# A change to a kernel

A Trainium2 kernel in Tile. Each change is traced through the code before it is run; then its result is given, and at the end why.

## The inputs

From the reference program:

~~~python
D_MODEL = 1024
BATCH = 1
SEQ = 2048
DEPTH = 1
N_MIXERS = 2
MEM_LEN = 256
GDN_HEADS = 8
GDN_HEAD_DIM = D_MODEL // GDN_HEADS
GDN_WIDTH = GDN_HEADS * GDN_HEAD_DIM
CONV_WIDTH = 4
CHUNK = 64
DIFF_HEADS = 8
DIFF_HEAD_DIM = D_MODEL // (2 * DIFF_HEADS)
DIFF_WIDTH = 2 * DIFF_HEADS * DIFF_HEAD_DIM
Q_BLOCK = 128
MEM_HEADS = 4
MEM_HEAD_DIM = 128
MEM_WIDTH = MEM_HEADS * MEM_HEAD_DIM
D_FF = 4 * D_MODEL
ALPHA = (2.0 * DEPTH) ** 0.25
BETA_INIT = (8.0 * DEPTH) ** -0.25
LN_EPS = 1e-5
RMS_EPS = 1e-6
GDN_IN = 4 * GDN_WIDTH + 2 * GDN_HEADS + MEM_WIDTH
DIFF_IN = 3 * DIFF_WIDTH + MEM_WIDTH
GDN_CAT = GDN_WIDTH + MEM_WIDTH
DIFF_CAT = DIFF_WIDTH + MEM_WIDTH
kernel_name = 'hybrid_gdn_diffattn_memxattn_deepnorm'
_drawn_inputs = setup_inputs
def setup_inputs(seed: int = 0) -> dict:
    key = jax.random.key(seed)
    ks = iter(jax.random.split(key, 40))
    nrm = lambda shape, s: jax.random.normal(next(ks), shape, jnp.float32) * s
    gain = lambda n: 1.0 + nrm((n,), 0.02)
    bias = lambda n: nrm((n,), 0.02)
    d = D_MODEL
    inp = {}
    inp['x'] = nrm((BATCH, SEQ, d), 1.0)
    inp['mem'] = nrm((BATCH, MEM_LEN, d), 1.0)
    inp['mem_ln_g'] = gain(d)
    inp['mem_ln_b'] = bias(d)
    inp['w_mem_kv'] = nrm((d, 2 * MEM_WIDTH), d ** -0.5)
    inp['l0_w_in'] = nrm((d, GDN_IN), d ** -0.5)
    inp['l0_conv_w'] = nrm((CONV_WIDTH, 3 * GDN_WIDTH), CONV_WIDTH ** -0.5)
    inp['l0_a_log'] = jnp.log(jax.random.uniform(next(ks), (GDN_HEADS,), jnp.float32, 1.0, 16.0))
    dt = jnp.exp(jax.random.uniform(next(ks), (GDN_HEADS,), jnp.float32, math.log(1e-3), math.log(1e-1)))
    inp['l0_dt_bias'] = dt + jnp.log(-jnp.expm1(-dt))
    inp['l0_gate_norm_w'] = gain(GDN_HEAD_DIM)
    inp['l0_w_out'] = nrm((GDN_CAT, d), GDN_CAT ** -0.5 * BETA_INIT)
    inp['l0_ln1_g'] = gain(d)
    inp['l0_ln1_b'] = bias(d)
    inp['l0_w_ff1'] = nrm((d, D_FF), d ** -0.5)
    inp['l0_w_ff2'] = nrm((D_FF, d), D_FF ** -0.5 * BETA_INIT)
    inp['l0_ln2_g'] = gain(d)
    inp['l0_ln2_b'] = bias(d)
    inp['l1_w_in'] = nrm((d, DIFF_IN), d ** -0.5)
    inp['l1_lambda_q1'] = nrm((DIFF_HEAD_DIM,), 0.1)
    inp['l1_lambda_k1'] = nrm((DIFF_HEAD_DIM,), 0.1)
    inp['l1_lambda_q2'] = nrm((DIFF_HEAD_DIM,), 0.1)
    inp['l1_lambda_k2'] = nrm((DIFF_HEAD_DIM,), 0.1)
    inp['l1_subln_w'] = gain(2 * DIFF_HEAD_DIM)
    inp['l1_w_out'] = nrm((DIFF_CAT, d), DIFF_CAT ** -0.5 * BETA_INIT)
    inp['l1_ln1_g'] = gain(d)
    inp['l1_ln1_b'] = bias(d)
    inp['l1_w_ff1'] = nrm((d, D_FF), d ** -0.5)
    inp['l1_w_ff2'] = nrm((D_FF, d), D_FF ** -0.5 * BETA_INIT)
    inp['l1_ln2_g'] = gain(d)
    inp['l1_ln2_b'] = bias(d)
    return inp
def setup_inputs(seed=0):
    import zlib
    import numpy as np
    out = dict(_drawn_inputs(seed))
    spreads = {}
    factors = {'mem_ln_g': 8.0,
     'mem_ln_b': 29.39,
     'l0_gate_norm_w': 26.736,
     'l0_ln1_g': 2.709,
     'l0_ln1_b': 2.8,
     'l0_ln2_g': 8.084,
     'l0_ln2_b': 8.148}
    for name, (base, spread) in spreads.items():
        noise = np.random.default_rng([zlib.crc32(name.encode()), seed]).standard_normal(out[name].shape)
        drawn = base * np.exp(spread * noise) if base else spread * noise
        out[name] = __import__('jax').numpy.asarray(drawn.astype(out[name].dtype))
    for name, factor in factors.items():
        out[name] = (out[name] * factor).astype(out[name].dtype)
    return out
~~~

## The kernel

This version passes the check below. Parts that the changes do not touch are left out, as marked.

~~~python
from contextlib import ExitStack
import concourse.bass as bass
import concourse.tile as tile
from concourse import mybir
from concourse._compat import with_exitstack
from concourse.masks import make_identity
F32 = mybir.dt.float32
F32R = mybir.dt.float32r
AF = mybir.ActivationFunctionType
ALU = mybir.AluOpType
AX = mybir.AxisListType
P = 128
TB = 512
NC = TB // P
D = 1024
KT = D // P
H = 8
MH = 4
# ... lines 19 to 23 left out
QO, KO, VO, ZO, AO, MO = 0, 1024, 2048, 3072, 4096, 4112
# ... lines 25 to 40 left out
        self.held = False
# ... lines 42 to 47 left out
class Ref:
    def __init__(self, buf, shape, steps=(), keys=None, p0=0, off=0, dims=None):
        self.buf, self.shape, self.steps, self.keys, self.p0 = buf, tuple(shape), steps, keys, p0
# ... lines 51 to 59 left out
    def __getitem__(self, idx):
        ix = idx if isinstance(idx, tuple) else (idx,)
        shape, off, dims = [], self.off, []
        for i, n in enumerate(self.shape):
# ... lines 64 to 67 left out
            if i and self.dims is not None:
# ... lines 69 to 71 left out
                elif isinstance(ix[i], slice):
                    lo, _, st = ix[i].indices(n)
# ... lines 74 to 140 left out
    def bitcast(self, dt):
        return self._with(self.shape, self.off, self.dims, "bitcast", (dt,), {})
    def part(self, *keys):
        return Ref(self.buf, self.shape, self.steps, frozenset(keys), self.p0, self.off, self.dims)
# ... lines 145 to 169 left out
class Recorder:
    def __init__(self, nc, tc):
        self.nc, self.tc, self.ops, self.shift, self.gate, self.base, self.join = nc, tc, [], 0, None, 0, []
# ... lines 173 to 175 left out
    def buf(self, pool, shape, dtype, tag, bufs, name):
        b = Buf(pool, shape, dtype, tag, bufs, name)
        self.tags.setdefault((pool.name, tag), []).append(b)
        dims, stride = [], 1
        for n in reversed(shape[1:]):
            dims.insert(0, (n, stride))
            stride *= n
        return Ref(b, shape, dims=dims if pool.name != "dr" else None)
    def add(self, eng, fn, name, args, kw):
# ... lines 185 to 275 left out
    def issue(self):
# ... lines 277 to 291 left out
        def ahead(b):
# ... lines 293 to 301 left out
        def place(o):
            for b in o.bufs:
                if not b.held:
                    if len(slots[b.key]) <= ahead(b):
                        wait[b.key].append(o)
# ... lines 307 to 312 left out
        def again(k):
            if wait[k]:
                w, wait[k] = sorted(set(wait[k]), key=lambda q: q.i), []
# ... lines 316 to 414 left out
):
    nc = tc.nc
    S = x.shape[1]
    NB = S // TB
    xtd = xt.rearrange("(k p) s -> p k s", p=P)
# ... lines 420 to 427 left out
    dr = ctx.enter_context(tc.tile_pool(name="dr", bufs=2, space=bass.MemoryType.DRAM))
# ... lines 429 to 431 left out
    def slot(name, tag="s0", dt=F32, shape=(P, TB)):
        return rec.buf(sp, shape, dt, tag, BUFS[tag], name)
    def small(name, shape, bufs=3, dt=F32):
        return rec.buf(sm, shape, dt, name, bufs, name)
    def bank(name, tag):
        return rec.buf(ps, (P, TB), F32, tag, PBUFS[tag], name)
# ... lines 438 to 463 left out
    rec = Recorder(nc, tc)
    BN_DIM = nc.vector.BN_STATS_DIM
    nc = rec
    def spot(*key):
        rec.base = PLACE.get(key, 0)
# ... lines 469 to 491 left out
    def split(src, hi, lo, eng=None):
        nc.scalar.copy(out=hi, in_=src)
        (eng or nc.vector).tensor_tensor(out=lo, in0=src, in1=hi.bitcast(F32), op=ALU.subtract)
    def pair():
        t = rec.buf(wp, (P, 2 * 1024), F32R, "whl", NW, "whl")
        return t, t[:, :1024].part(*range(KT)), t[:, 1024:].part(*range(100, 100 + KT))
    def hilo(src, eng=None):
        t, hi, lo = pair()
# ... lines 500 to 502 left out
        hi, lo = hi.rearrange("p (k f) -> p k f", k=KT), lo.rearrange("p (k f) -> p k f", k=KT)
        return [hi[:, k].part(k) for k in range(KT)], [lo[:, k].part(100 + k) for k in range(KT)]
    def mm3(o, lh, ll, rh, rl, start, stop, **kw):
        nc.tensor.matmul(o, lh, rh, start=start, stop=False, **kw)
        nc.tensor.matmul(o, lh, rl, start=False, stop=False, **kw)
        nc.tensor.matmul(o, ll, rh, start=False, stop=stop, **kw)
# ... lines 509 to 512 left out
    wsc = [rec.buf(dr, (P, 2 * 1024), F32, "wsc%d" % u, 1, "wsc") for u in range(4 * H + MH)]
    def load_in(b, u):
        if b == 0:
            rt = rec.buf(wp, (P, 1024), F32, "wraw", NR, "wraw")
            nc.sync.dma_start(out=rt, in_=w_in[u])
            t, hi, lo = hilo(rt)
            nc.sync.dma_start(out=wsc[u], in_=t.bitcast(F32))
        else:
            t, hi, lo = pair()
            nc.sync.dma_start(out=t.bitcast(F32), in_=wsc[u])
        return as_cols(hi, lo)
# ... lines 524 to 526 left out
        hi, lo = hilo(rt)[1:]
# ... lines 528 to 564 left out
    def tok_tile(name):
        return rec.buf(tp, (P, D), F32, "tok", 8, name)
    def T_tiles():
        return [[rec.buf(tp, (P, 2, TB), F32R, "tt", 8, "T%d" % i) for _ in range(KT // 2)] for i in range(2)]
    def T_of(T, i, k):
        return T[i][k // 2][:, k % 2]
# ... lines 571 to 573 left out
    def split_in_place(hi, lo, src):
        raw = lo.bitcast(F32)
        nc.sync.dma_start(out=raw, in_=src)
        nc.scalar.copy(out=hi, in_=raw)
        nc.vector.tensor_tensor(out=lo, in0=raw, in1=hi.bitcast(F32), op=ALU.subtract)
# ... lines 579 to 605 left out
        rec.shift = -400
        w = load_cols(w_mem_k, h)
        rec.shift = 0
# ... lines 609 to 614 left out
    def memory_values():
        av = [bank("amv", "acc") for _ in range(2)]
        for kk in range(4):
            w = load_rows(w_mem_v, kk, 0)
            for m in range(2):
                for j in range(2):
                    k = kk * 2 + j
                    mm3(av[m], mx[kk][:, 0, j, m * P:(m + 1) * P], mx[kk][:, 1, j, m * P:(m + 1) * P],
                        w[0][:, j], w[1][:, j], k == 0, k == KT - 1)
        for m in range(2):
            st = [slot("mst", "th", F32R) for _ in range(2)]
            split(av[m], *st)
            for i in range(2):
                c = (2 + i) * M + m * P
                nc.sync.dma_start(out=mscr[:, :, c:c + P].rearrange("h p e -> p h e"),
                                  in_=st[i].bitcast(F32).rearrange("p (h e) -> p h e", h=MH))
    def gate_rows(a, xs, ks):
        rec.join = [q for x in xs for q, w, *_ in x.buf.log if w and q.eng == "SP"]
        rec.shift -= 9999
        for k, x in zip(ks, xs):
            q = slice(32 * (k % 4), 32 * (k % 4) + 32)
            nc.tensor.matmul(a[q], abw[:, k], x, start=k < 4, stop=k >= 4)
        rec.shift += 9999
        rec.join = []
    def gates(b, a):
        ab = slot("ab", "th")
        nc.scalar.copy(out=ab, in_=a)
        pab = bank("pab", "m")
# ... lines 643 to 645 left out
        for c in range(NC):
            nc.vector.tensor_reduce(out=pv[:, :, c], in_=pab[:, c * P:(c + 1) * P].rearrange("p (j f) -> p f j", j=4)[:, :16],
                                    op=ALU.add, axis=AX.X)
# ... lines 649 to 656 left out
        nc.vector.tensor_tensor(out=y, in0=pv[:, 0:H], in1=dtb.unsqueeze(2).to_broadcast(sh), op=ALU.add)
        eb = small("geb", sh, 1)
        nc.scalar.activation(eb, pv[:, H:2 * H], AF.Exp, scale=-1.0)
        t = small("gt", sh, 1)
        nc.vector.scalar_tensor_tensor(out=t, in0=y, scalar=-1.0, in1=y, op0=ALU.mult, op1=ALU.max)
        e = small("ge", sh, 1)
        nc.scalar.activation(e, t, AF.Exp, scale=-1.0)
# ... lines 664 to 667 left out
        nc.vector.tensor_tensor(out=s, in0=e, in1=d, op=ALU.mult)
        z = small("gz", sh, 1)
        nc.vector.tensor_tensor(out=z, in0=s, in1=s, op=ALU.mult)
        p = small("gp", sh, 1)
        nc.vector.tensor_scalar_mul(p, z, 1.0 / 17.0)
        for q in (15.0, 13.0, 11.0, 9.0, 7.0, 5.0, 3.0):
            nc.vector.scalar_tensor_tensor(out=p, in0=p, scalar=1.0 / q, in1=z, op0=ALU.add, op1=ALU.mult)
        nc.vector.scalar_tensor_tensor(out=p, in0=p, scalar=1.0, in1=s, op0=ALU.add, op1=ALU.mult)
        r = small("gr", sh, 1)
        nc.vector.tensor_scalar_max(r, y, 0.0)
        nc.vector.scalar_tensor_tensor(out=p, in0=p, scalar=2.0, in1=r, op0=ALU.mult, op1=ALU.add)
        g = small("gg", sh, 1)
        nc.vector.tensor_tensor(out=g, in0=p, in1=nea.unsqueeze(2).to_broadcast(sh), op=ALU.mult)
        pg = bank("pg", "m")
# ... lines 682 to 684 left out
        G = {}
# ... lines 686 to 696 left out
        nc.scalar.activation(G["el"].rearrange("p h c -> p (h c)"), pg[:, 32:64], AF.Exp)
        eg = small("eg", sh, 1)
        nc.scalar.activation(eg, gc, AF.Exp)
        G["neg"] = small("neg", sh, 2)
        nc.vector.tensor_scalar_mul(G["neg"], eg, -1.0)
        nc.vector.tensor_scalar_add(eb, eb, 1.0)
        G["beta"] = small("beta", sh, 2)
        nc.vector.reciprocal(G["beta"], eb)
        G["betah"] = small("betah", sh, 2)
        nc.vector.tensor_scalar_mul(G["betah"], G["beta"], 0.5)
        pt = bank("pgt", "m")
        nc.tensor.transpose(pt[:96, :P], g3.rearrange("p j h c -> p (j h c)"), ident)
        gct = small("gct", [32, P], 1)
        nc.vector.tensor_copy(gct, pt[:32, :P])
        scr = rec.buf(dr, (32, P), F32, "scr", 2, "scr")
        nc.sync.dma_start(out=scr, in_=gct)
        G["scr"] = scr
# ... lines 714 to 719 stand in the diff
        th = slot("th", "th")
        nc.scalar.activation(th, a, AF.Tanh, scale=0.5)
        nc.vector.scalar_tensor_tensor(out=c, in0=th, scalar=1.0, in1=a, op0=ALU.add, op1=ALU.mult)
        return c
    def dense(b, h, T, G, w0=None):
        res = {}
        for nm, o in (("q", QO), ("k", KO), ("v", VO)):
            w = w0 if w0 and nm == "q" else load_in(b, o // P + h)
            a = bank("a" + nm, "acc")
            project(a, w, T)
            c = slot("c" + nm, "d")
            th = slot("th", "th")
            if True:
                gi = o // P + h
                raw = rec.buf(tp, (P, TB + 3 + 56), F32, "raw", 2, "raw")
                nc.scalar.copy(out=raw[:, 3:TB + 3], in_=a)
                nc.gpsimd.tensor_copy(raw[:, 0:3], halo[:, gi].part(gi))
                if b < NB - 1:
                    nc.gpsimd.tensor_copy(halo[:, gi].part(gi), raw[:, TB:TB + 3])
                nc.scalar.activation(c, a, AF.Copy, scale=cw[:, 72 + gi:73 + gi])
                for j in range(3):
                    nc.vector.scalar_tensor_tensor(out=c, in0=raw[:, j:j + TB], scalar=cw[:, j * 24 + gi:j * 24 + gi + 1],
                                                   in1=c, op0=ALU.mult, op1=ALU.add)
                nc.scalar.activation(th, c, AF.Tanh, scale=0.5)
                nc.vector.scalar_tensor_tensor(out=c, in0=th, scalar=1.0, in1=c, op0=ALU.add, op1=ALU.mult)
            res[nm] = c
            if nm in "qk" and (b, h) not in PLAIN:
                if "kq" not in res:
                    res["kq"] = [rec.buf(tp, (P, 2, TB), F32R, "kq%d" % u, 1, "kq") for u in range(2)]
                i = "kq".index(nm)
# ... lines 750 to 752 left out
        kd = res["kd"] = slot("kd", "s0")
        for n, nm in enumerate("kq"):
            pt = bank("pt" + nm, par)
# ... lines 756 to 761 left out
            if nm == "k":
                for c in range(NC - (b == NB - 1)):
                    nc.scalar.activation(kd[:, c * P:(c + 1) * P], pt[:, c * P:(c + 1) * P], AF.Copy,
                                         scale=G["ekd"][:, h, c:c + 1])
# ... lines 766 to 771 left out
        nc.gpsimd.tensor_tensor(out=res["vbs"], in0=G["betah"][:, h], in1=rk, op=ALU.mult)
        bh = res["bh"] = small("bh", [P, NC])
        nc.gpsimd.tensor_tensor(out=bh, in0=G["beta"][:, h], in1=rk, op=ALU.mult)
        nc.gpsimd.tensor_tensor(out=bh, in0=bh, in1=rk, op=ALU.mult)
        res["nbe"] = small("nbe", [P, NC], 4)
        nc.gpsimd.tensor_tensor(out=res["nbe"], in0=bh, in1=G["neg"][:, h], op=ALU.mult)
        return res
    def invert(L, par):
        Lq = small("Lq", [P, NC, 32], 2)
        for q in range(4):
            r = slice(32 * q, 32 * q + 32)
            nc.scalar.copy(out=Lq[r], in_=L[r, :, 32 * q:32 * q + 32])
# ... lines 784 to 786 left out
        for p in range(2):
            rows = slice(64 * p + 32, 64 * p + 64)
# ... lines 789 to 796 left out
        nc.vector.scalar_tensor_tensor(out=Lc, in0=Lf[:, 16:32], scalar=half[:, 1:2], in1=Lc,
                                       op0=ALU.mult, op1=ALU.add)
        Xc = small("Xc", [P, 16, NC], 2)
        nc.vector.tensor_copy(Xc, i16.unsqueeze(2).to_broadcast([P, 16, NC]))
        B = small("Bc", [P, 16, NC], 2)
        for j in range(15):
            w = j + 1
            nc.vector.stream_shuffle(B[:, :w], Xc[:, :w], [j] * 16 + [16 + j] * 16)
            nc.vector.tensor_tensor(out=B[:, :w], in0=B[:, :w],
                                    in1=Lc[:, j:j + 1].to_broadcast([P, w, NC]), op=ALU.mult)
            nc.vector.tensor_tensor(out=Xc[:, :w], in0=Xc[:, :w], in1=B[:, :w], op=ALU.subtract)
# ... lines 808 to 867 left out
        nc.scalar.copy(out=Y3[:32, :, 32:64], in_=N3[:32])
# ... lines 869 to 872 left out
        nc.scalar.copy(out=YP[64:].part(0), in_=Y3[64:, 0:2, 64:])
# ... lines 874 to 876 left out
        nc.scalar.copy(out=Q.rearrange("p (c f) -> p c f", c=2), in_=pq)
# ... lines 878 to 889 left out
    def gdn_a(b, h, r, G):
# ... lines 891 to 917 left out
        for c0 in range(0, NC, 2):
# ... lines 919 to 929 left out
            nc.vector.tensor_tensor(out=at3[:, c0:c0 + 2], in0=pkq[:, :, 1], in1=at3[:, c0:c0 + 2], op=ALU.mult)
        Y3 = invert(dl3, par)
        pv = trans(v3, "ptv")
        vb = slot("vb", "s0")
        vb3 = v4(vb)
        for c in range(NC):
            nc.scalar.activation(vb3[:, c], pv[:, c], AF.Copy, scale=vbs[:, c:c + 1])
        qd = slot("qd", "s0")
        used = slice(0 if b else P, TB)
        nc.scalar.activation(qd[:, used], gb[:, used], AF.Exp)
        nc.vector.tensor_tensor(out=qd[:, used], in0=qd[:, used], in1=q[:, used], op=ALU.mult)
        qd3 = v4(qd)
        return dict(k3=k3, kd3=kd3, vb3=vb3, at3=at3, qd3=qd3, Y3=Y3, nbe=r["nbe"], e4=r["e4"])
    def gdn_b(b, h, A, G, z, cat):
        k3, kd3, vb3, at3, qd3, Y3, nbe, e4 = (
            A[n] for n in ("k3", "kd3", "vb3", "at3", "qd3", "Y3", "nbe", "e4"))
        sc = lambda n, c: G[n][:, h, c:c + 1]
        Sh = state[h]
        po = v4(bank("po", "pb"))
        for c in range(NC):
            pc = bank("pc", "pb")
            begun, more = b > 0 or c > 0, b < NB - 1 or c < NC - 1
            R = vb3[:, c]
            if begun:
# ... lines 954 to 956 left out
                nc.vector.scalar_tensor_tensor(out=R, in0=pc[:, 0:P], scalar=nbe[:, c:c + 1], in1=vb3[:, c],
                                               op0=ALU.mult, op1=ALU.add)
            nc.tensor.matmul(pc[:, P:2 * P], Y3[:, c], R, start=True, stop=True)
            vt = small("vt", [P, P], 2)
            nc.scalar.copy(out=vt, in_=pc[:, P:2 * P])
# ... lines 962 to 964 left out
            if more and begun:
                nc.vector.scalar_tensor_tensor(out=Sh, in0=Sh, scalar=sc("el", c), in1=pc[:, 2 * P:3 * P],
                                               op0=ALU.mult, op1=ALU.add)
            elif more:
# ... lines 969 to 972 left out
        nc.gpsimd.tensor_tensor(out=m4, in0=m4, in1=e4, op=ALU.add)
        ro = small("ro", [P, NC])
        nc.gpsimd.tensor_tensor(out=ro, in0=m4, in1=mhalf, op=ALU.pow)
        on = slot("on", "on")
        on3 = v4(on)
        for c in range(NC):
            nc.scalar.activation(on3[:, c], po[:, c], AF.Copy, scale=ro[:, c:c + 1])
        pt = bank("pto", "pb")
        for c in range(NC):
            nc.tensor.transpose(pt[:, c * P:(c + 1) * P], on3[:, c], ident)
        nc.vector.scalar_tensor_tensor(out=cat, in0=pt, scalar=gnwh, in1=z, op0=ALU.mult, op1=ALU.mult)
    def mem_proj(b, h, T):
        w = load_in(b, 4 * H + h)
        a = bank("amq", "acc")
        project(a, w, T)
        mq, mkv = (rec.buf(tp, (P, 2, TB), F32R, "tok", 8, n) for n in ("mq", "mkv"))
# ... lines 989 to 991 left out
    def mem_attn(h, mq, mkv, cat):
        scale = P ** -0.5
        t = tok_tile("pr")
        pr = [t[:, j * TB:(j + 1) * TB].rearrange("p (t m) -> p t m", t=2).part(j) for j in range(2)]
        for j in range(2):
            sps = bank("sps", MB).rearrange("p (t m) -> p t m", t=2)
            for t in range(2):
                c = 2 * j + t
                mm3(sps[:, t], mq[:, 0, c * P:(c + 1) * P], mq[:, 1, c * P:(c + 1) * P], mkv[:, 0, :M], mkv[:, 0, M:], True, True)
# ... lines 1001 to 1003 left out
            nc.vector.tensor_scalar_mul(nm, mx, -scale)
            su = small("su", [P, 2])
            for t in range(2):
                nc.scalar.activation(pr[j][:, t], sps[:, t], AF.Exp, bias=nm[:, t:t + 1], scale=scale,
                                     accum_out=su[:, t:t + 1])
            rc = small("rc", [P, 2])
            nc.vector.reciprocal(rc, su)
            for t in range(2):
                nc.scalar.activation(pr[j][:, t], pr[j][:, t], AF.Copy, scale=rc[:, t:t + 1])
        pm = [rec.buf(tp, (P, 2, TB), F32R, "tok", 8, "pm") for m in range(2)]
        for m in range(2):
            pT = bank("pmT", MB)
            for c in range(NC):
                nc.tensor.transpose(pT[:, c * P:(c + 1) * P], pr[c // 2][:, c % 2, m * P:(m + 1) * P], ident)
            split(pT, pm[m][:, 0], pm[m][:, 1])
        po = bank("pmo", MB)
        for m in range(2):
            mm3(po, mkv[:, 1, m * P:(m + 1) * P], mkv[:, 1, M + m * P:M + (m + 1) * P], pm[m][:, 0], pm[m][:, 1], m == 0, m == 1)
        nc.vector.tensor_copy(cat, po)
    MB = "m"
    PLAIN = {(1, 5), (1, 6), (1, 7), (3, 7)}
# ... lines 1025 to 1031 stand in the diff
             ("S4", "B22", "A", True, (0, 1)))
    HU = FF // 512
    NP = FF // 256
    tsc = {(u, i): rec.buf(dr, (P, 1024), F32, "tsc%d%s" % (u, i), 1, "tsc")
           for u in range(HU) for i in ("T1", "T2", "T3", "T4")}
    xsc = {}
    def sub(o, x, y, op=ALU.subtract):
        nc.vector.tensor_tensor(out=o, in0=x, in1=y, op=op)
    def quad_sums(B, src, dst, j):
        c = slice(j * TB, (j + 1) * TB)
        for n in range(4):
            nc.sync.dma_start(out=B[n], in_=src[n // 2, n % 2][:, c])
        for i, o, x, y in (("T1", 0, 1, 0), ("T3", 1, 3, 1), ("T2", 3, 3, 0), ("T4", 2, 2, 3)):
            sub(B[o], B[x], B[y])
            nc.sync.dma_start(out=dst[i][:, c].part(j), in_=B[o])
    def keep_sums(u, j):
        quad_sums([slot("wq", "d") for _ in range(4)],
                  {(h, n): w_ff2[u + HU * h, n] for h in range(2) for n in range(2)},
                  {i: tsc[u, i] for i in ("T1", "T2", "T3", "T4")}, j)
    OK = ((0, 1, 2, 3, 8, 9), (4, 5, 6, 7, 10, 11))
    OU = ((0, 1, 4), (2, 3, 5))
    wos = {(u, i): rec.buf(dr, (P, 1024), F32, "wos%d%s" % (u, i), 1, "wos")
           for u in range(3) for i in ("T1", "T2", "T3", "T4")}
    xo, Xd = {}, {}
    LATE = (7, 11)
    def keep_out_sums(u, j):
        B = [t[:, n * TB:(n + 1) * TB].part(n) for t in
             (rec.buf(wp, (P, 1024), F32, "wraw", NR, "wq") for _ in range(2)) for n in range(2)]
        quad_sums(B, {(h, n): w_out[OU[h][u], n] for h in range(2) for n in range(2)},
                  {i: wos[u, i] for i in ("T1", "T2", "T3", "T4")}, j)
    EARLY = 3
    wfs = {(p, n): rec.buf(dr, (P, 2 * 1024), F32, "wfs%d%d" % (p, n), 1, "wfs") for p in range(EARLY) for n in range(4)}
# ... lines 1064 to 1067 left out
    def keep_ff(p):
        r0, r1 = raw_ff(p), raw_ff(p + NP)
        (a11, a12), (a21, a22) = ([r[:, i * TB:(i + 1) * TB].part(i) for i in range(2)] for r in (r0, r1))
        w = {}
        def place(n, i, src):
            if n not in w:
                w[n] = [rec.buf(tp, (P, 1024), F32R, "tok", 8, "wk") for _ in range(2)]
            split(src, *(t[:, i * TB:(i + 1) * TB].part(i) for t in w[n]))
        def store(n, half=2):
            for u in range(2):
                nc.sync.dma_start(out=wfs[p, n][:, u * 1024:u * 1024 + half * TB].part(u),
                                  in_=w[n][u][:, :half * TB].bitcast(F32))
        place(0, 0, a11)
        place(0, 1, a12)
        store(0)
        place(1, 1, a22)
        sub(a22, a21, a22, ALU.add)
        sub(a21, a11, a21)
        sub(a11, a22, a11)
        place(1, 0, a11)
        store(1)
        sub(a12, a12, a11)
        place(2, 0, a22)
        place(2, 1, a12)
        store(2)
        place(3, 0, a21)
        store(3, 1)
    def cat_tile():
        t = tok_tile("cat")
        return [t[:, n * TB:(n + 1) * TB].part(n) for n in range(2)]
    def deliver(i, k, c, x):
        h = int(k in OK[1])
        n = OK[h].index(k)
# ... lines 1101 to 1106 left out
        if i == 0:
            keep(("A11", "A12")[h], c)
        elif h == 0:
            fetch("A11", x)
            sub(x, x, c)
            keep("S3", x)
        else:
            keep("A22", c)
            y, z = cat_tile()
            fetch("S3", x)
            fetch("A11", y)
            fetch("A12", z)
            sub(x, c, x)
            if k in (6, 7):
                Xd[k] = slot("xh", "d", F32R), slot("xl", "s0", F32R)
                split(x, *Xd[k])
            else:
                keep("S2", x)
            sub(y, y, x, ALU.add)
# ... lines 1126 to 1128 left out
        rec.gate = None
    def halves(tag, n, dt=F32R):
        for _ in range(n):
# ... lines 1132 to 1135 left out
        for _ in range(n):
# ... lines 1137 to 1143 left out
    def second_half(ys, T0d, B, between):
# ... lines 1145 to 1154 left out
        K2 = range(KT // 2)
# ... lines 1156 to 1187 left out
    def ff1(s, ys, T0d, B):
        for n, _, _, _, _ in SEVEN:
# ... lines 1190 to 1216 left out
        def rest(p):
# ... lines 1218 to 1227 left out
            else:
                r0, r1 = raw(p), raw(p + NP)
                a11, a12 = (r0[:, c].part(i) for i, c in enumerate((K0, K1)))
                a21, a22 = (r1[:, c].part(i) for i, c in enumerate((K0, K1)))
# ... lines 1232 to 1278 left out
            keep("A11", p, c00)
            product(a, w["S4"], "B22", True, True)
            nc.scalar.activation(c01, a, AF.Relu)
            nc.scalar.activation(c01, c01, AF.Square)
            s1, s2 = (rec.buf(tp, (P, TB + 3 + 56), F32, "raw", 2, "hs")[:, :TB] for _ in range(2))
            sub(s1, c01, c11, ALU.add)
            keep("S1", p, s1)
            sub(c01, c00, c01)
            keep("S3", p, c01)
            sub(s2, s1, c00)
            keep("S2", p, s2)
            sub(c10, c10, s2)
            keep("S4", p, c10)
        second_half(ys, T0d, B, lambda: [begin(p) for p in range(early)])
        for p in range(NP):
            spot(s, p, "F")
            rest(p)
            spot(None)
# ... lines 1297 to 1299 left out
    def ff2(s, x1d):
        ys = [tok_tile("y") for _ in range(2 * NC)]
        fresh = [[True, True] for _ in range(2 * NC)]
        gb = []
        def tokens(ts):
            for t in ts:
                nc.sync.dma_start(out=ys[t], in_=x1d[t])
        n1 = {}
        def rows1(ts):
            for i, v in enumerate((ln1_g, ln1_b)):
                for nh in range(2):
                    c = slice(nh * TB, (nh + 1) * TB)
                    if (i, nh) not in n1:
                        n1[i, nh] = slot("ln1", "iv")
                        nc.sync.dma_start(out=n1[i, nh], in_=v[c].partition_broadcast(P))
                    for t in ts:
                        yh = ys[t][:, c].part(nh)
                        nc.vector.tensor_tensor(out=yh, in0=yh, in1=n1[i, nh], op=(ALU.mult, ALU.add)[i])
        def affine(v, tag):
            t = rec.buf(tp, (P, D), F32, tag, 1, "l2" + tag)
            nc.sync.dma_start(out=t, in_=v.partition_broadcast(P))
            gb.append(t)
        def add(t, nh, a):
            yh = ys[t][:, nh * 512:(nh + 1) * 512].part(nh)
            nc.vector.scalar_tensor_tensor(out=yh, in0=yh, scalar=ALPHA if fresh[t][nh] else 1.0, in1=a,
                                           op0=ALU.mult, op1=ALU.add)
            fresh[t][nh] = False
        def norm2(t):
            layer_norm(ys[t], gb[0], gb[1], od[2 * s * NC + t])
        def xpart(n, u, last):
            src = xsc[n][:, 2 * u:2 * u + 2].part(2 * u, 2 * u + 1)
            if not last:
                hi, lo = (rec.buf(tp, (P, 2, TB), F32R, "tt", 8, "X%d" % i) for i in range(2))
                split_in_place(hi, lo, src)
                return [(hi[:, j], lo[:, j]) for j in range(2)]
            r = []
            for j in range(2):
                hi, lo = slot("xh", "d", F32R), slot("xl", "s0", F32R)
                split_in_place(hi, lo, xsc[n][:, 2 * u + j].part(2 * u + j))
                r.append((hi, lo))
            return r
        def wpart(n, u):
            if n in ("T1", "T2", "T3", "T4"):
                t, hi, lo = pair()
                split_in_place(hi, lo, tsc[u, n])
                return hi.rearrange("p (k f) -> p k f", k=2), lo.rearrange("p (k f) -> p k f", k=2)
            return load_rows(w_ff2, u + HU * (n[1] == "2"), int(n[2]) - 1)
        banks, pe_op = {}, [None, None]
        tags = {"A": ("ga0", "ga1", "pb", "pb"), "B": ("acc", "acc", "acc", "m")}
        tags["C"] = tags["B"]
        for n, (xn, wn, bn, on, (th, nh)) in enumerate(SEVEN):
            if not on:
                banks[bn] = [bank("f2" + bn, g) for g in tags[bn]]
            last = n == len(SEVEN) - 1
            LT = (4 if 2 * s + 2 >= NB else 3) if last else 0
            xs, ws = {}, {}
            def part(u, t):
                if u not in xs:
                    if last:
                        rec.gate = pe_op[1]
                    xs[u] = xpart(xn, u, last)
                    rec.gate = None
                    ws[u] = wpart(wn, u)
                for j in range(2):
                    h, l = xs[u][j]
                    mm3(banks[bn][t], h[:, t * P:(t + 1) * P], l[:, t * P:(t + 1) * P], ws[u][0][:, j], ws[u][1][:, j],
                        u == 0 and j == 0 and not on, u == HU - 1 and j == 1, skip_group_check=on)
            for u in range(HU - LT):
                rec.gate = pe_op[0]
                if n < 2 and u > 3:
                    tokens((4 * n + u - 4,))
                if n < 2 and u > 3:
# ... lines 1372 to 1377 stand in the diff
                    pe_op[0] = rec.ops[-1]
                    if n == 5 and u == 1:
                        pe_op[1] = rec.ops[-1]
                    if u == HU - 1:
                        add(NC * th + t, nh, banks[bn][t])
                if last and u < 4:
                    next_block(2 * s + 2, u)
                    if u == 3:
                        next_block(2 * s + 2, 4)
            if last:
                for t in range(NC):
                    for u in range(HU - LT, HU):
                        part(u, t)
                    rec.shift = -40 if t == NC - 1 else 0
                    add(NC * th + t, nh, banks[bn][t])
                    norm2(t)
# ... lines 1394 to 1400 stand in the diff
            nc.sync.dma_start(out=raw[i * KT:(i + 1) * KT].part(i), in_=v.rearrange("(k p) -> k p", p=P))
        pt = bank("pln", "m")
        nc.tensor.transpose(pt[:, :4 * KT], raw, ident[:4 * KT, :4 * KT])
        nc.vector.tensor_copy(lnc, pt[:, :4 * KT])
    def first_tokens():
        a = bank("warm", "m")
        for _ in range(10):
            nc.tensor.matmul(a[:, :P], ones, ones, start=True, stop=True)
        T, xs = T_tiles(), []
        rt = rec.buf(wp, (P, KT, P), F32, "wraw", NR, "wraw")
        wt, hi, lo = pair()
        hi, lo = hi.rearrange("p (k f) -> p k f", k=KT), lo.rearrange("p (k f) -> p k f", k=KT)
        for k in range(KT):
            if k % 2 == 0:
                xj = tok_tile("xj").rearrange("p (k f) -> p k f", k=2)
            if k in W0K:
                w = slice(k, W0K[k])
                kw = range(k, W0K[k])
                nc.sync.dma_start(out=rt[:, w].part(*kw), in_=w_in[0].rearrange("p (k f) -> p k f", k=KT)[:, w])
                split(rt[:, w].part(*kw), hi[:, w].part(*kw), lo[:, w].part(*(100 + i for i in kw)))
            xk = xj[:, k % 2].part(k % 2)
            nc.sync.dma_start(out=xk, in_=xtd[:, k, 0:TB])
            split(xk, T_of(T, 0, k), T_of(T, 1, k))
            xs.append(xk)
        nc.sync.dma_start(out=abw[:, :, :16], in_=w_ab.rearrange("p (k f) -> p k f", k=KT))
        ahead["ab"] = bank("aab", "acc")
        gate_rows(ahead["ab"], xs, range(KT))
        nc.sync.dma_start(out=wsc[0], in_=wt.bitcast(F32))
        return T, ([hi[:, k].part(k) for k in range(KT)], [lo[:, k].part(100 + k) for k in range(KT)])
    ahead = {}
    def next_block(b, step):
        if b >= NB:
            return
        if step < 4:
            if step == 0:
                ahead["T"], ahead["x"], ahead["ab"] = T_tiles(), [], bank("aab", "acc")
            k = 2 * step
            c = slice(b * TB, (b + 1) * TB)
            if b % 2:
                xj = rec.buf(wp, (P, 1024), F32, "wraw", NR, "xj").rearrange("p (k f) -> p k f", k=2)
                nc.sync.dma_start(out=xj, in_=xtd[:, k:k + 2, c])
                split(xj, *(t[step] for t in ahead["T"]))
                ahead["x"] += [xj[:, j] for j in range(2)]
                batch = 4
            else:
                for j in range(2):
                    xj = slot("xj", "s0")
                    nc.sync.dma_start(out=xj, in_=xtd[:, k + j, c])
                    split(xj, *(T_of(ahead["T"], i, k + j).part(j) for i in range(2)))
                    ahead["x"].append(xj)
                batch = KT
            n = len(ahead["x"])
# ... lines 1453 to 1459 stand in the diff
        r, A, z = {}, {}, {}
        for t in range(H + 2):
            spot(b, t, "B")
            if t >= 2:
                c = cat_tile()
                gdn_b(b, t - 2, A.pop(t - 2), G, z.pop(t - 2), c[0])
                deliver(i, t - 2, *c)
            spot(b, t, "A")
            if 1 <= t <= H:
                A[t - 1] = gdn_a(b, t - 1, r.pop(t - 1), G)
            spot(b, t, "D")
            if t < H:
                r[t] = dense(b, t, T, G, None if t else w0)
            spot(b, t, "Z")
# ... lines 1474 to 1481 stand in the diff
            spot(b, t, "Y")
            if b == 0 and t >= MEMORY:
                memory(t - MEMORY)
            spot(b, t, "K")
            if b == 1 and t in KEEP_FF:
                rec.shift = 100
                rec.gate = rec.ops[-1]
                keep_ff(KEEP_FF[t])
                rec.shift, rec.gate = 0, None
            spot(b, t, "O")
            if b == 1 and 1 <= t <= 6:
                rec.gate = None
                keep_out_sums((t - 1) // 2, (t - 1) % 2)
                rec.gate = None
        spot(None)
    OUT = (("A11", "B11", "E", (), False), ("A12", "B21", "F", (), False), ("S2", "T2", "A", ((1, 0),), False),
           ("S3", "T3", "C", ((1, 1),), False), ("S1", "T1", "A", ((1, 1),), True), ("S4", "B22", "A", ((0, 1),), True),
           ("A22", "T4", "C", ((1, 0),), True))
# ... lines 1500 to 1502 left out
    def out_seven(s, x1d, T0d):
        ys = [tok_tile("y") for _ in range(2 * NC)]
        fresh = [[True, True] for _ in range(2 * NC)]
        E, F = [], []
        def add(t, nh, a):
            yh = ys[t][:, nh * 512:(nh + 1) * 512].part(nh)
            nc.vector.scalar_tensor_tensor(out=yh, in0=yh, scalar=ALPHA if fresh[t][nh] else 1.0, in1=a,
                                           op0=ALU.mult, op1=ALU.add)
            fresh[t][nh] = False
        def operand(n, name, u):
            if name == "S2" and u == 1:
                return [Xd[6], Xd[7]]
            if not XH[n][u]:
                x = []
                for j in range(2):
                    k = 2 * u + j
                    hi = slot("xh", "d" if n % 2 or k < 5 else "on", F32R)
                    lo = slot("xl", "s0" if n == 5 else "s0", F32R)
                    split_in_place(hi, lo, xo[name][:, k].part(k))
                    x.append((hi, lo))
                return x
            hi, lo = (rec.buf(tp, (P, 2, TB), F32R, g, 8 if g == "tt" else 1, "X%d" % i) for i, g in enumerate(XH[n][u]))
            split_in_place(hi, lo, xo[name][:, 2 * u:2 * u + 2].part(2 * u, 2 * u + 1))
            return [(hi[:, j], lo[:, j]) for j in range(2)]
        def weights(name, u):
            if name[0] == "T":
                t, hi, lo = pair()
                split_in_place(hi, lo, wos[u, name])
                return hi.rearrange("p (k f) -> p k f", k=2), lo.rearrange("p (k f) -> p k f", k=2)
            return load_rows(w_out, OU[int(name[1]) - 1][u], int(name[2]) - 1)
        banks, xs, ws, held = {}, {}, {}, {}
        at = {"A": ("acc", "acc", "acc", "m"), "C": ("pb", "pb", "ga0", "ga1")}
        def part(n, t, u, first, last):
            xn, wn, bn, outs, on = OUT[n]
            if (n, u) not in xs:
                rec.gate = held.get(GATE.get(n))
                spot(s, n, u, "X")
                xs[n, u] = operand(n, xn, u)
                spot(s, n, u, "W")
                ws[n, u] = weights(wn, u)
                spot(None)
                rec.gate = None
            x, w = xs[n, u], ws[n, u]
            if (bn, t) not in banks:
                banks[bn, t] = bank("ao", at[bn][t] if bn in at else "acc")
            a = banks[bn, t]
            for j in range(2):
                h, l = x[j]
                mm3(a, h[:, t * P:(t + 1) * P], l[:, t * P:(t + 1) * P], w[0][:, j], w[1][:, j],
                    first and j == 0 and not on, last and j == 1, skip_group_check=on)
            held.setdefault((n, t), rec.ops[-1])
            if not last:
                return
            if bn == "E":
                E.append(slot("e", "d"))
                nc.scalar.copy(out=E[t], in_=a)
            if bn == "F":
                F.append(slot("f", "s0"))
                sub(F[t], a, E[t], ALU.add)
            for th, nh in outs:
                add(NC * th + t, nh, a)
# ... lines 1564 to 1574 left out
        T = T_tiles()
        def first(t):
            spot(s, t, "n")
            standardize(ys[t], x1d[t])
            spot(None)
            if t % 2:
                keep_T(ys, T, T0d, t // 2)
        def rows(th):
            rec.gate = held[GATE["y", th]]
            for t in range(NC):
                nc.sync.dma_start(out=ys[NC * th + t], in_=xd[2 * s * NC + NC * th + t])
            rec.gate = None
        def sums(th):
            for t in range(NC):
                if not th:
                    add(t, 0, F[t])
                for nh in range(1 - th, 2):
                    add(NC * th + t, nh, E[t])
# ... lines 1593 to 1600 left out
        rec.shift = 100
        sums(1)
        rec.shift = 0
        wide(4, (1,))
        rec.shift = 100
        sums(0)
        rec.shift = 0
# ... lines 1608 to 1610 left out
        return ys[NC:], T
    def keep_T(ys, T, T0d, tp):
        c = slice(tp * 2 * P, (tp + 1) * 2 * P)
        for k in range(0, KT, 2):
            pt = bank("pt", ("acc", "m")[k // 2 % 2])
# ... lines 1616 to 1619 left out
            st = slot("st", "th")
            for j in range(2):
                affine_T(st[:, 2 * j * P:2 * (j + 1) * P], pt[:, 2 * j * P:2 * (j + 1) * P], k + j)
            hi, lo = (T[i][k // 2][:, :, c].part(tp) for i in range(2))
            split(st.rearrange("p (k f) -> p k f", k=2), hi, lo)
            nc.sync.dma_start(out=T0d[:, k:k + 2, c].part((k // 2, tp)), in_=st.rearrange("p (k f) -> p k f", k=2))
    for s in range(NB // 2):
        x1d = [rec.buf(dr, (P, D), F32, "x1d%d" % t, 1, "x1d") for t in range(2 * NC)]
        T0d = rec.buf(dr, (P, KT, TB), F32, "T0d", 1, "T0d")
        for n in ("A11", "A12", "A22", "S1", "S2", "S3", "S4"):
            xo[n] = rec.buf(dr, (P, 6, TB), F32, "xo" + n, 1, "xo")
        inv = inverse_tiles()
        for i in range(2):
            b = 2 * s + i
            if b == 0:
                T, w0 = first_tokens()
                columns()
                G = gates(b, ahead["ab"])
            else:
                T, w0, G = ahead["T"], ahead["w0"], ahead["G"]
            mixer(b, T, w0, G)
            if i == 0:
                for k in range(5):
                    next_block(b + 1, k)
# ... lines 1644 to 1649 stand in the diff
    def cols(w):
        return w.reshape(KT, P, -1, P).transpose(2, 1, 0, 3).reshape(-1, P, KT * P)
    def rows(w):
        return w.reshape(-1, 2, P, w.shape[1] // 512, 512).transpose(0, 3, 2, 1, 4).reshape(-1, w.shape[1] // 512, P, 1024)
    i = {k: np.asarray(v) for k, v in i.items()}
    w = i["l0_w_in"]
    d = {
        "x": i["x"],
        "xt": i["x"][0].T,
        "mem": i["mem"],
        "mem_ln_g": i["mem_ln_g"],
        "mem_ln_b": i["mem_ln_b"],
        "w_mem_k": cols(i["w_mem_kv"][:, :MH * P]),
        "w_mem_v": rows(i["w_mem_kv"][:, MH * P:]),
        "w_in": cols(np.concatenate([w[:, :AO], w[:, MO:]], axis=1)),
        "w_ab": w[:, AO:MO].reshape(KT, P, 16).transpose(1, 0, 2).reshape(P, KT * 16),
        "conv_w": i["l0_conv_w"].reshape(96, P).T,
# ... lines 1667 to 1678 left out
def kernel(**inputs):
# ... lines 1680 to 1685 left out
    for name, a in layouts(inputs).items():
        arrays[f"in_{name}_dram"] = a
        args.append(nc.dram_tensor(f"in_{name}_dram", a.shape, _mybir.dt.from_np(a.dtype), kind="ExternalInput").ap())
    args.append(nc.dram_tensor("out_0_dram", arrays["in_x_dram"].shape, _mybir.dt.float32, kind="ExternalOutput").ap())
# ... lines 1690 to 1693 left out
~~~

## The check

Each version is built for the chip and then run in the instruction-level simulator with its race detector on. The run must end, and the outputs must be finite and agree with the reference within bounds. A version can fail by a data race, a semaphore race, a deadlock, NaN or inf, wrong values, a read of memory that it has not written, or a refusal by the build. The simulator fills memory that was never written with NaN and refuses most reads of bytes that still belong to an earlier tile. Tile gives a tile its slot at its first write; tiles of one tag take their slots in the order in which the code first writes them, while other ready work may be reordered; a deadlock over slots is found when the kernel is built.

## Change 1, to the kernel above

~~~diff
--- before.py
+++ after.py
@@ -714,6 +714,10 @@
         return G
     KQE = nc.vector
     def gate(b, h, T):
+        if b in Z_BLOCKS and h < 2 * ZH:
+            c = slot("cz", "d")
+            nc.sync.dma_start(out=c, in_=zsc[b, h])
+            return c
         a = bank("az", "acc")
         project(a, load_in(b, ZO // P + h), T)
         c = slot("cz", "d")
@@ -1025,7 +1029,7 @@
     KEEP_FF = {2: 0, 3: 1, 4: 2}
     Z_AT = {i + 1: (i,) for i in range(H)}
     MEMORY = 1
-    MEM_AT = {5: 0, 6: 1, 7: 2, 8: 3}
+    MEM_AT = {b: {5 + (b == 3) + h: h for h in range(MH)} for b in range(NB)}
     W0K = {0: 2, 2: 4, 4: 8}
     SEVEN = (("A11", "B11", "A", False, (0, 0)), ("S3", "T3", "C", False, (1, 1)), ("S2", "T2", "A", True, (1, 0)),
              ("A22", "T4", "C", True, (1, 0)), ("S1", "T1", "A", True, (1, 1)), ("A12", "B21", "B", False, (0, 0)),
@@ -1372,6 +1376,11 @@
                     rows1((4 * n + u - 4,))
                 if n == 3 and u in (2, 3):
                     affine(*((ln2_g, "kq0"), (ln2_b, "kq1"))[u - 2])
+                if s == 0 and (n, u) in SUMS_AT:
+                    spot(n, u, "zS")
+                    i = SUMS_AT.index((n, u))
+                    (gate_weight_sums if i < ZH else gate_token_sums)(i if i < ZH else i - ZH)
+                    spot(None)
                 rec.gate = None
                 for t in range(NC):
                     part(u, t)
@@ -1394,7 +1403,91 @@
                     rec.shift = 0
             if xn == "S1":
                 for t in range(NC):
+                    rec.shift = 30 + 45 * t
                     norm2(NC + t)
+                rec.shift = 0
+    Z_BLOCKS = (2, 3)
+    ZH = 2
+    SUMS_AT = ((2, 0), (2, 4), (3, 0), (3, 3), (3, 6), (4, 1))
+    zsc = {(b, h): rec.buf(dr, (P, TB), F32, "zsc%d%d" % (b, h), 1, "zsc") for b in Z_BLOCKS for h in range(2 * ZH)}
+    zws = {n: rec.buf(dr, (P, ZH * TB), F32, "zws" + n, 1, "zws") for n in ("T1", "T2", "T3", "T4")}
+    zxs = {n: rec.buf(dr, (P, KT // 2, TB), F32, "zxs" + n, 1, "zxs") for n in ("S1", "S2", "S3", "S4", "A22")}
+    def gate_weight_sums(j):
+        w = [w_in[ZO // P + j + ZH * nh] for nh in range(2)]
+        quad_sums([slot("wq", "d") for _ in range(4)],
+                  {(h, nh): w[nh][:, h * TB:(h + 1) * TB] for h in range(2) for nh in range(2)},
+                  {n: zws[n][:, j * TB:(j + 1) * TB] for n in zws}, 0)
+    def gate_token_sums(k):
+        a11, a12, a21, a22 = (slot("xq", "d") for _ in range(4))
+        for b, lo, hi in zip(Z_BLOCKS, (a11, a21), (a12, a22)):
+            for x, kk in ((lo, k), (hi, k + KT // 2)):
+                nc.sync.dma_start(out=x, in_=xtd[:, kk, b * TB:(b + 1) * TB])
+        nc.sync.dma_start(out=zxs["A22"][:, k].part(k), in_=a22)
+        sub(a22, a21, a22, ALU.add)
+        sub(a21, a11, a21)
+        sub(a11, a22, a11)
+        sub(a12, a12, a11)
+        for n, x in (("S1", a22), ("S3", a21), ("S2", a11), ("S4", a12)):
+            nc.sync.dma_start(out=zxs[n][:, k].part(k), in_=x)
+    def gate_seven(T):
+        K2 = KT // 2
+        def tokens(n):
+            if n in ("A11", "A12"):
+                ks = range(K2 * (n == "A12"), K2 * (n == "A12") + K2)
+                return [(T_of(T, 0, k), T_of(T, 1, k)) for k in ks]
+            x = []
+            for k in range(K2):
+                hi, lo = slot("xh", "d", F32R), slot("xl", "s0", F32R)
+                split_in_place(hi, lo, zxs[n][:, k].part(k))
+                x.append((hi, lo))
+            return x
+        def weights(n):
+            w = []
+            for jp in range(ZH // 2):
+                t, hi, lo = pair()
+                if n[0] == "T":
+                    split_in_place(hi, lo, zws[n][:, jp * 2 * TB:(jp + 1) * 2 * TB].part(2 * jp, 2 * jp + 1))
+                else:
+                    h, nh = int(n[1]) - 1, int(n[2]) - 1
+                    for i in range(2):
+                        for u, v in enumerate((hi, lo)):
+                            c = slice(u * 1024 + h * TB, u * 1024 + (h + 1) * TB)
+                            nc.sync.dma_start(out=v[:, i * TB:(i + 1) * TB].bitcast(F32),
+                                              in_=wsc[ZO // P + 2 * jp + i + ZH * nh][:, c])
+                w += [(hi[:, i * TB:(i + 1) * TB], lo[:, i * TB:(i + 1) * TB]) for i in range(2)]
+            return w
+        def finish(th, nh, j, a, c):
+            g = slot("th", "th")
+            nc.scalar.activation(g, a, AF.Tanh, scale=0.5)
+            nc.vector.scalar_tensor_tensor(out=c, in0=g, scalar=1.0, in1=a, op0=ALU.add, op1=ALU.mult)
+            nc.sync.dma_start(out=zsc[Z_BLOCKS[th], nh * ZH + j], in_=c)
+        tags = {"A": ("ga0", "ga1", "pb", "pb"), "B": ("acc", "acc", "acc", "m")}
+        tags["C"] = tags["B"]
+        banks, held, met = {}, {}, set()
+        for n, (xn, wn, bn, on, q) in enumerate(SEVEN):
+            spot(n, 0, "zX")
+            x = tokens(xn)
+            spot(n, 0, "zW")
+            w = weights(wn)
+            spot(None)
+            if not on:
+                banks[bn] = [bank("az", g) for g in tags[bn]]
+            for j in range(ZH):
+                a = banks[bn][j]
+                for k in range(K2):
+                    c = slice(k * P, (k + 1) * P)
+                    mm3(a, w[j][0][:, c], w[j][1][:, c], *x[k], k == 0 and not on, k == K2 - 1, skip_group_check=on)
+                if q == (0, 1):
+                    finish(*q, j, a, slot("cz", "d"))
+                elif (q, j) not in held:
+                    if j % 2 == 0:
+                        t = tok_tile("z")
+                        for i in range(2):
+                            held[q, j + i] = t[:, i * TB:(i + 1) * TB].part(i)
+                    nc.scalar.copy(out=held[q, j], in_=a)
+                else:
+                    sub(held[q, j], a, held[q, j], ALU.add)
+                    finish(*q, j, held[q, j], held[q, j])
     def columns():
         raw = small("lnr", [4 * KT, P], 1)
         for i, v in enumerate((ln1_g, ln1_b, mem_ln_g, mem_ln_b)):
@@ -1453,7 +1546,8 @@
             if n % batch == 0:
                 gate_rows(ahead["ab"], ahead["x"][n - batch:], range(n - batch, n))
         else:
-            ahead["w0"] = load_in(b, 0)
+            if b != Z_BLOCKS[0]:
+                ahead["w0"] = load_in(b, 0)
             ahead["G"] = gates(b, ahead["ab"])
     def mixer(b, T, w0, G):
         i = b % 2
@@ -1474,8 +1568,8 @@
             for n in Z_AT.get(t, ()):
                 z[n] = gate(b, n, T)
             spot(b, t, "M")
-            if t in MEM_AT:
-                h = MEM_AT[t]
+            if t in MEM_AT[b]:
+                h = MEM_AT[b][t]
                 c = cat_tile()
                 mem_attn(h, *mem_proj(b, h, T), c[0])
                 deliver(i, H + h, *c)
@@ -1644,6 +1738,9 @@
         ys, T = out_seven(s, x1d, T0d)
         ff1(s, ys, T0d, first_half(T))
         ff2(s, x1d)
+        if s == 0:
+            gate_seven(ahead["T"])
+            ahead["w0"] = load_in(Z_BLOCKS[0], 0)
     rec.issue()
 def layouts(i):
     import numpy as np
~~~

### Trace

1. The hunks in order.
 - `gate`: for `b in (2, 3)` and `h < 4` it loads tag "d" slot `cz` from DRAM `zsc[b, h]`; otherwise it projects as before.
 - `MEM_AT` becomes a table per block: {5:0..8:3}, and for b == 3 {6:0..9:3}.
 - `ff2`: at s == 0 and six (n, u) places, weight or token sums are made in "d" slots and stored to `zws` and `zxs`.
 - `norm2` after S1 gets a `rec.shift` of 30 + 45t, then 0.
 - New DRAM buffers `zsc`, `zws`, `zxs`; new functions `gate_weight_sums`, `gate_token_sums`, `gate_seven`, the last using tags "d", "s0", "whl", "th", "tok" and banks of ga0, ga1, pb, acc, m.
 - `next_block` skips `load_in(2, 0)`; the call moves behind `gate_seven` at s == 0.
 - `mixer` reads `MEM_AT[b]`.

2. `gate` first. `zsc` holds keys (2, 0..3) and (3, 0..3). `finish` writes `zsc[Z_BLOCKS[th], nh * ZH + j]`: th, nh, j in {0, 1} give all eight. The weights pair j with `j + ZH * nh`, the same head index. The names match.

3. `MEM_AT`. The mixer runs t = 0..H+1 = 0..9. For b == 3 the key 9 is reached, so all four memory heads are computed in every block. That closes.

4. `SUMS_AT` has six entries. i = 0, 1 go to `gate_weight_sums(0)` and `(1)`; i = 2..5 go to `gate_token_sums(0..3)`. The loop is `for u in range(HU - LT)` with HU = D_FF / 512 = 8 and LT = 0 before the last product, so (3, 6) and (4, 1) are reached. Every `zws` column half and every `zxs` k in 0..3 is written before `gate_seven` reads it in the code.

5. Weight sums. `src` is (h, nh) -> `w[nh][:, h*512:(h+1)*512]`, shape (128, 512), then cut by `[:, 0:512]`. `quad_sums` forms T1 = B12 - B11, T3 = B22 - B12, T2 = B22 - T1, and "T4" = B21 - T2. Each store names a slice of `zws[n]` at j*512. The later `.part(0)` is on `dst[i][:, c].part(j)` with j = 0 for both heads, while the read names parts (0, 1). Does the keyed dependence cover the j = 1 write? Both writes carry key 0, and the read's key set includes 0, so both are met by the read. The second write also shares a key with the first and is merely ordered more strictly. That closes.

6. Token sums. b = 2 fills a11 (k) and a12 (k+4); b = 3 fills a21 and a22. A22 is stored before `sub(a22, a21, a22, ALU.add)`, a write after a read of one tile, which Tile orders. Then S1 = A21+A22, S3 = A11-A21, S2 = S1-A11, S4 = A12-S2. The stores match the names. Both inputs and the output of each `sub` are SBUF tiles starting at partition 0, legal on the Vector engine.

7. Algebra of `SEVEN`. A = A11·B11 gives (0,0). C = S3·T3 gives (1,1). A += S2·T2 gives (1,0). C += A22·T4, with the flipped sign, completes (1,0). A += S1·T1 completes (1,1). B = A12·B21 completes (0,0). A += S4·B22 is (0,1) alone. Each of (0,0), (1,1) and (1,0) thus gets exactly two contributions per j, and (0,1) one final one.

8. Matmul shapes: lhsT `w[j][0][:, c]` is 128x128, rhs `x[k]` is 128x512, output one bank of 512 fp32. `start` is True only at k == 0 of a fresh bank, which clears that bank's bits; later products with `on` accumulate. Banks are separate per j. Legal.

9. The direct weights: `wsc[u]` holds hi in columns 0..1023 and lo in 1024..2047. The slice `u*1024 + h*512` picks hi or lo of the K half. `wsc[24 + i + 2*nh]` was stored at b = 0 through `gate`'s `load_in(0, 24+h)`. Written before read.

10. Now the output branch, run by hand for n = 0, q = (0, 0), ZH = 2.
 - j = 0: `elif (q, j) not in held` is true. `j % 2 == 0`, so `t = tok_tile("z")`, and the loop `for i in range(2): held[q, j + i] = ...` enters both held[(0,0), 0] and held[(0,0), 1]. Then `nc.scalar.copy(out=held[q, j], in_=a)` writes columns 0..511 of t only.
 - j = 1: the test asks whether ((0,0), 1) is absent from `held`. It was entered at j = 0, so the test is false and control goes to `else`.
 - There, `sub(held[q, j], a, held[q, j], ALU.add)` reads columns 512..1023 of t.

11. Does anything write those columns first? t is a fresh "tok" tile of (128, 1024); its sole earlier write is the j = 0 copy into part 0. No DMA, memset or copy names part 1. `met = set()` is made beside `held` but no printed line adds to it or tests it, so it guards nothing. The read has no producer.

12. What do the bytes hold? Tag "tok" has 8 slots, and `ys` of `ff2`, `cat` and `pr` tiles have used them. The bytes belong to an earlier tile that the new one replaced; they were not written under the new tile. The check refuses such a read, and where nothing was ever written the bytes hold NaN. Either way it is a read of unwritten data. Schedule does not change this: the missing write does not exist in the program.

13. Middle and last trips: n = 1, q = (1,1), and n = 2, q = (1,0), repeat the same pattern with j = 1. At n = 3, 4 and 5 j = 1 takes `else` again, adding to a value already passed through the gate; `zsc` would be stored twice and be wrong even if the read were allowed.

14. Remaining places. `banks[bn]` creates four banks but only j = 0, 1 are used, so "pb" twice, one "acc" and "m" stay unwritten. A tile takes its slot at first write; how the recorder's `ahead(b)` counts such buffers is left out, so no deadlock is claimed. `BUFS` and `PBUFS` are also left out. `ahead["w0"]` is set after `gate_seven` and before block 2 reads it. `ahead["T"]` for block 2 supplies A11 and A12, which is right, and `mixer(2)` uses it afterwards.

15. Weighing: the algebra, names and shapes close. The one fault on every schedule is the uninitialised second half of the held "tok" tile, first met in product 0 at j = 1, long before outputs are compared. The expected failure is a refused read of bytes that the new tile has not written. A slot deadlock from unused banks is the lesser alternative, resting on unseen lines.

Verdict before the run: it reads memory that it has not written, or goes out of bounds (chance of passing: 3 in 100).

### Result

The version read memory that it had not written, or went out of bounds.

~~~text
RuntimeError: Attempt to read data for sbuf tensor z_15346 (id: 2169) accessed memory that's potentially conflicting with
  - y_13403 (line 46, id: 1894)
~~~

## Trying a fix

Steps 10 to 12 found this fault: z_15346 is the tile from `tok_tile("z")`, and its unwritten half still belongs to y_13403, a `ys` tile. A repair must copy each (q, j) on its first visit; recording visits in the idle `met` does that and keeps tile sharing.

~~~diff
--- before.py
+++ after.py
@@ -1480,5 +1480,6 @@
                 if q == (0, 1):
                     finish(*q, j, a, slot("cz", "d"))
-                elif (q, j) not in held:
+                elif (q, j) not in met:
+                    met.add((q, j))
                     if j % 2 == 0:
                         t = tok_tile("z")
~~~

Both halves of each `z` tile now get a copy before any `sub` reads them: j = 0 creates the tile and enters both keys, j = 1 skips creation and copies. Each of (0,0), (1,1) and (1,0) is then finished once, on its second product. No tile or bank is added. What remains is a fault that the refused read hid. Chance of passing: 88 in 100.

The patched version passed the check.

The passing run confirms that both halves of every `z` tile are written before they are read, that the build ends without a deadlock, and that the outputs agree with the reference; the patched version was not run on a chip. The patch cures the fault and gives up nothing of the change. The forecast's slot risk, a guess at left-out lines, did not show. No printed line repeats the slip.

## Why change 1 failed

The deciding rule, that most reads of bytes that still belong to an earlier tile are refused, comes from the stated check. Before the change there was no `gate_seven`: `gate` took each head from its own projected bank and held no partial sum. A chip would be harmed too, by the code alone (not run): old values would be added into the gate, and `finish` would run at j = 1 on both visits of each of (0,0), (1,1) and (1,0).

The trace in hindsight. The trace's verdict was right. Step 10 decided it, by running j = 0 and j = 1 by hand against `not in held`, and step 11 confirmed that no line fills or tests `met`. Step 12 left open a refused read or NaN; the result settles it as a refusal. The second fault, in step 13, a sum added to an already gated value and a second store to `zsc`, is absent from the patched version: each of the three summed quadrants is copied on its first visit and finished once on its second. Step 15 calls the unwritten half the one fault on every schedule; the second fault of step 13 stood on every schedule too. Step 14 counts one "acc" and one "m" bank as unwritten, but "C" and "B" each leave one of both, so it is two of each. It left the slot question of the unused banks to `ahead(b)`, `BUFS` and `PBUFS`, which are left out. The patched version keeps those banks, so they do not deadlock its build.

To carry over. When a change uses one dictionary both to hold slices of a shared tile and to decide between a first write and an accumulate, run the second index by hand and check whether allocation for the pair has already marked it as visited before its half is written.
